# A change to a kernel

A Trainium2 kernel in Tile for eight cores. Each change is traced through the code before it is run; then its result is given, and at the end why.

## The inputs

From the reference program:

~~~python
D_MODEL = 1024
BATCH = 1
SEQ = 512
DEPTH = 1
SSM_HEADS = 16
SSM_HEAD_DIM = 64
SSM_WIDTH = SSM_HEADS * SSM_HEAD_DIM
SSM_GROUPS = 2
SSM_STATE = 128
SSM_CONV = 4
SSM_CHUNK = 256
SSM_CONV_WIDTH = SSM_WIDTH + 2 * SSM_GROUPS * SSM_STATE
MLA_HEADS = 8
MLA_Q_RANK = 384
MLA_KV_RANK = 256
MLA_NOPE_DIM = 128
MLA_ROPE_DIM = 64
MLA_V_DIM = 128
MLA_WIDTH = MLA_HEADS * MLA_V_DIM
MIX_WIDTH = SSM_WIDTH + MLA_WIDTH
ATTN_BLOCK = 128
ROPE_THETA = 10000.0
IN_SPLITS = (SSM_WIDTH, SSM_CONV_WIDTH, SSM_HEADS, MLA_Q_RANK, MLA_KV_RANK, MLA_ROPE_DIM)
IN_WIDTH = sum(IN_SPLITS)
PEER_HEADS = 8
PEER_N_KEYS = 128
PEER_N_EXPERTS = PEER_N_KEYS ** 2
PEER_HALF_DIM = 128
PEER_TOPK = 16
PEER_TOKEN_BLOCK = 128
DEEPNORM_ALPHA = (2.0 * DEPTH) ** 0.25
DEEPNORM_BETA = (8.0 * DEPTH) ** -0.25
NORM_EPS = 1e-5
kernel_name = 'hybrid_ssd_mla_peer_block'
~~~

## The kernel

This version passes the check below. Parts that the changes do not touch are left out, as marked.

~~~python
import numpy as np
from concourse import mybir
import concourse.bass as bass
AL = mybir.AluOpType
AF = mybir.ActivationFunctionType
F32, F16, BF, I32 = mybir.dt.float32, mybir.dt.float16, mybir.dt.bfloat16, mybir.dt.int32
X = mybir.AxisListType.X
G8 = [list(range(8))]
ALPHA = 2.0 ** 0.25
EPS = 1e-5
# ... lines 11 to 19 stand in the diff
    import ml_dtypes
    f16 = np.zeros((128, 520), np.float16)
    p = np.arange(128)[:, None]
    f = np.arange(128)[None, :]
    f16[:, 0:128] = p == f
    f16[:, 128:256] = f >= p
    for e in range(2):
        f16[[e, 32 + e], 256 + e * 128:384 + e * 128] = 1
        f16[[e, 32 + e], 512 + e] = 1
        f16[64 + e, 514 + e] = 1
    f32 = np.zeros((128, 256), np.float32)
    f32[:, 0:128] = 0.5 * ((p % 64) == (f % 64))
    f32[:, 128:256] = np.broadcast_to(np.arange(128, dtype=np.int32)[None, :], (128, 128)).view(np.float32)
    half = 32
    inv = (10000.0 ** (-np.arange(half, dtype=np.float64) / half))
    ang = np.arange(512, dtype=np.float64)[None, :] * inv[:, None]
    cs = np.concatenate([np.cos(ang), np.cos(ang), -np.sin(ang), np.sin(ang)], 0).astype(np.float32)
    it = np.repeat(np.arange(128, dtype=np.float16), 16)
    it = np.broadcast_to(it[None, :], (128, 2048)).copy()
    bf = np.zeros((128, 512), np.float32)
    bf[:, 0:128] = p == f
    bf[:, 128:256] = 1.0
# ... lines 42 to 53 stand in the diff
    pid = nc.partition_id()
    grp = pid // 4
    with tc.sbuf_pool(name="big", bufs=1) as pool, tc.sbuf_pool(name="sm", bufs=1) as sm, \
            tc.psum_pool(name="ps", bufs=1) as psp:
        def T(name, shape, dt, off):
# ... lines 59 to 77 stand in the diff
        lnt = [[sm.tile([128, 512], BF, name=f"ln{a}{b}") for b in range(2)] for a in (2,)]
# ... lines 79 to 129 stand in the diff
        V_.memset(eps[:, 2:3], -0.5)
        V_.memset(eps[:, 3:4], 0.5)
        def rsq_pool(dst, var):
            P_.tensor_scalar(out=dst, in0=var, scalar1=EPS, scalar2=None, op0=AL.add)
            P_.tensor_tensor(out=dst, in0=dst, in1=eps[:, 2:3], op=AL.pow)
# ... lines 135 to 177 stand in the diff
        M = T("M", [128, 2, 1280], F16, A0 + 9216)
        cbT = T("cbT", [128, 1280], F16, C0 + 10368)
        xdt = T("xdt", [128, 8, 64], F16, C0 + 12928)
        yS = T("yS", [128, 512], F16, C0 + 13952)
        yf = T("yf", [128, 512], F16, C0 + 14976)
        Pm = T("Pm", [128, 4, 512], F16, L1 + 13312 + 9216)
# ... lines 184 to 191 stand in the diff
        acT = sm.tile([128, 20], F32, name="acT")
        nac = sm.tile([128, 8], F32, name="nac")
# ... lines 194 to 203 stand in the diff
            V_.tensor_tensor(out=tmp[:, 1, :], in0=o[64:128, :], in1=cs[64:128, :], op=AL.mult)
# ... lines 205 to 286 stand in the diff
                uu = T(f"u{j}", [128, 528], F16, C0 + j * 1056)
# ... lines 288 to 307 stand in the diff
                                     scalar1=acT[:, 4 * j + e:4 * j + e + 1], scalar2=0.0, op0=AL.subtract, op1=AL.min)
            for j in range(4):
                w = 512 - 128 * j
                S_.activation(dec[:, :, off[j]:off[j] + 128], seg[:, j, :, :], AF.Exp)
                for e in range(2):
# ... lines 313 to 353 stand in the diff
            V_.tensor_tensor(out=xdt[:].rearrange("p (j e) d -> p j e d", j=4), in0=xp[:].rearrange("p (j e d) -> p j e d", j=4, e=2),
                             in1=a4[:, :, 2:4].unsqueeze(3).to_broadcast([128, 4, 2, 64]), op=AL.mult)
            for j in range(4):
                o = ps((128, 512), F16)
                for i in range(j, 4):
                    T_.transpose(o[:, i * 128:(i + 1) * 128], Pm[:, i, j * 128:(j + 1) * 128], id16)
# ... lines 360 to 366 left out
                o = ps(tag="pj")
# ... lines 368 to 376 left out
            for j in range(4):
                T_.matmul(o[:, j * 128:512], Vt[:, j, :], PT[:, j, j * 128:512], start=(j == 0), stop=True,
                          skip_group_check=(j > 0))
            S_.copy(yM[:], o[:])
            cbm(3)
            for j in range(4):
                w = 512 - 128 * j
                for e in range(2):
                    T_.matmul(yp[e * 64:(e + 1) * 64, j * 128:512], xdt[:, 2 * j + e, :], M[:, e, off[j]:off[j] + w],
# ... lines 386 to 422 stand in the diff
        sqr = T("sqr", [128, 8, 64], BF, 68608)
        x2T = T("x2T", [128, 8, 64], F16, 69632)
        rsb = sm.tile([128, 64], F32, name="rsb")
        st2 = sm.tile([128, 3, 64], F32, name="st2")
        mr = sm.tile([128, 2, 64], F16, name="mr")
        rm = T("rm", [128, 8, 64], F16, 70656)
        pM, pS, pn = ps(tag="pj"), ps(tag="pj"), ps((128, 128))
# ... lines 430 to 434 left out
        V_.tensor_tensor(out=rm[:], in0=ho[:], in1=p3(pM), op=AL.add)
        V_.tensor_tensor(out=rSg[:], in0=rS[:], in1=gS[:], op=AL.mult)
        S_.activation(sqS[:], rS[:], AF.Square)
        for d in range(8):
            for R in range(8):
                T_.matmul(pS[:, d * 64:(d + 1) * 64], Wo[:, R, d * 128:(d + 1) * 128], rSg[:, R, :], start=(R == 0), stop=(R == 7))
# ... lines 441 to 446 stand in the diff
        V_.tensor_tensor(out=sqr[:], in0=r16[:], in1=r16[:], op=AL.mult)
        pm = ps((128, 128))
        for d in range(8):
            T_.matmul(pm[:, 0:64], onesbf, r16[:, d, :], start=(d == 0), stop=(d == 7))
        for d in range(8):
            T_.matmul(pm[:, 64:128], onesbf, sqr[:, d, :], start=(d == 0), stop=(d == 7))
        V_.tensor_scalar(out=mr[:, 0, :], in0=pm[:, 0:64], scalar1=1.0 / 1024, scalar2=None, op0=AL.mult)
        V_.tensor_tensor(out=st2[:, 0, :], in0=mr[:, 0, :], in1=mr[:, 0, :], op=AL.mult)
        V_.scalar_tensor_tensor(out=st2[:, 1, :], in0=pm[:, 64:128], scalar=1.0 / 1024, in1=st2[:, 0, :], op0=AL.mult, op1=AL.subtract)
        V_.tensor_tensor(out=r16[:], in0=r16[:], in1=bc8(mr[:, 0, :]), op=AL.subtract)
        S_.activation(st2[:, 2, :], st2[:, 1, :], AF.Ln, bias=eps[:, 0:1])
        S_.activation(mr[:, 1, :], st2[:, 2, :], AF.Exp, scale=-0.5)
        V_.tensor_tensor(out=r16[:], in0=r16[:], in1=gbm[:, 0], op=AL.mult)
        xa = [T(f"xa{h}", [128, 8, 256], F16, 32768 + 4096 * h) for h in range(2)]
        for h in range(2):
            sl = slice(4 * h, 4 * h + 4)
# ... lines 463 to 466 left out
        xk = lambda k: xa[k // 4][:, :, (k % 4) * 64:(k % 4 + 1) * 64]
        Vx = T("Vx", [128, 16, 1024], BF, C0)
        v = i_["v_table"][0].rearrange("(n p) d -> p n d", p=128)
        V_.tensor_copy(Vx[0:1, 0:16:8, 0:1], xa[1][0:1, 0:2, 0:1])
        for h in range(2):
            nc.sync.dma_start(out=Vx[:, h * 8:(h + 1) * 8, :], in_=v[:, h * 8:(h + 1) * 8, :])
# ... lines 473 to 478 stand in the diff
            for k in range(8):
                T_.matmul(o[:], Wq[:, k, h * 128:(h + 1) * 128], xk(k), start=(k == 0), stop=(k == 7))
            S_.copy(qT[:, h, :], o[:])
        x2 = sm.tile([128, 512], F16, name="x2")
        o = ps((128, 512), F16)
# ... lines 484 to 508 left out
        V_.tensor_scalar(out=tv[:].bitcast(I32), in0=t16_[:].bitcast(I32), scalar1=~0x7F, scalar2=None, op0=AL.bitwise_and)
        V_.tensor_scalar(out=ti[:, :, 0, :], in0=t16_[:, :, 0, :].bitcast(I32), scalar1=0x7F, scalar2=7,
                         op0=AL.bitwise_and, op1=AL.logical_shift_left)
        V_.tensor_scalar(out=ti[:, :, 1, :], in0=t16_[:, :, 1, :].bitcast(I32), scalar1=0x7F, scalar2=None, op0=AL.bitwise_and)
        V_.tensor_copy(nm[:, :, 0, :], tv[:, :, 0, 0:1])
        V_.tensor_scalar(out=nm[:, :, 1, :], in0=tv[:, :, 1, 0:1], scalar1=1.0, scalar2=None, op0=AL.add)
        V_.tensor_tensor(out=tv[:], in0=tv[:], in1=nm[:].to_broadcast([128, 4, 2, 16]), op=AL.subtract)
        NCD = 54
        cv = T("cv", [128, 4, NCD], F32, 50688)
# ... lines 518 to 532 left out
        V_.scalar_tensor_tensor(out=cv[:].bitcast(I32), in0=cv[:].bitcast(I32), scalar=~0x3FFF, in1=ci[:],
                                op0=AL.bitwise_and, op1=AL.bitwise_or)
# ... lines 535 to 544 left out
        V_.tensor_scalar(out=tw[:].bitcast(I32), in0=tt[:].bitcast(I32), scalar1=~0x3FFF, scalar2=None, op0=AL.bitwise_and)
        S_.activation(tw[:], tw[:], AF.Tanh, bias=eps[:, 3:4], scale=0.5)
        V_.tensor_scalar(out=ij[:, 0], in0=tt[:].bitcast(I32), scalar1=0x780, scalar2=7,
                         op0=AL.bitwise_and, op1=AL.logical_shift_right)
        V_.tensor_scalar(out=ij[:, 2], in0=tt[:].bitcast(I32), scalar1=0x3800, scalar2=11,
                         op0=AL.bitwise_and, op1=AL.logical_shift_right)
        V_.tensor_scalar(out=ij[:, 1], in0=tt[:].bitcast(I32), scalar1=0x7F, scalar2=None, op0=AL.bitwise_and)
# ... lines 552 to 555 left out
        V_.tensor_scalar(out=td[:], in0=tw[:], scalar1=-1.0, scalar2=1.0, op0=AL.mult, op1=AL.add)
        V_.reciprocal(td[:], td[:])
        V_.scalar_tensor_tensor(out=tw[:], in0=tw[:], scalar=1.0, in1=td[:], op0=AL.add, op1=AL.mult)
        V_.tensor_reduce(out=sme[:, :, 0], in_=tw[:], axis=X, op=AL.add)
        V_.reciprocal(sme[:, :, 1], sme[:, :, 0])
        V_.tensor_tensor(out=pkk[:, :, 2, 0:16], in0=tw[:], in1=sme[:, :, 1:2].to_broadcast([128, 4, 16]), op=AL.mult)
# ... lines 562 to 570 left out
        Gs = [T(f"Gs{c}", [128, 8, 16, 16], F16, 40960 + 4096 * c) for c in range(4)]
        Gr = [T(f"Gr{c}", [128, 8, 16, 16], F16, 57344 + 4096 * c) for c in range(4)]
        AS = T("AS", [128, 8, 16], F16, 73728)
        AR = T("AR", [128, 16, 16], F16, 73984)
        for c in range(4):
# ... lines 576 to 578 left out
            V_.tensor_tensor(out=AR[:], in0=iot16[:, 0:16, :], in1=bc(pg[0], 16), op=AL.is_equal)
            V_.tensor_tensor(out=AR[:], in0=AR[:], in1=bc(pg[2], 16), op=AL.mult)
            V_.tensor_tensor(out=AI[:, c].rearrange("p (s r) t -> p s r t", s=8), in0=AS[:].unsqueeze(2).to_broadcast([128, 8, 16, 16]),
                             in1=AR[:].unsqueeze(1).to_broadcast([128, 8, 16, 16]), op=AL.mult)
            for b in range(4):
# ... lines 584 to 590 stand in the diff
                                                     remote_sem=cc.sems[0], rearrange=A2A)
                cc.wait_inc(cc.sems[0], inc, acquire=[Gr[c][:]])
        hg = T("hg", [128, 16, 512], F16, C0 + 32768)
# ... lines 594 to 606 stand in the diff
        r3 = T("rr3", [128, 512], F32, 57344)
        ob = T("ob", [128, 2, 256], BF, 59392)
        st3 = sm.tile([128, 4, 6], F32, name="st3")
        fins = {}
        def vpart(d):
            o = ps(tag="pj")
# ... lines 613 to 616 left out
        def vsum(d):
            nh, c = d // 4, d % 4
            if nh == 0:
                fins[c] = ps((128, 128), tag="m")
            for R in range(8):
                T_.matmul(fins[c][nh * 64:(nh + 1) * 64, :], vr[d][:, R, :], id16, start=(R == 0), stop=(R == 7),
                          skip_group_check=True)
            if nh == 1:
                cs_ = slice(c * 128, (c + 1) * 128)
                V_.scalar_tensor_tensor(out=r3[:, cs_], in0=x2[:, cs_], scalar=ALPHA, in1=fins[c][:], op0=AL.mult, op1=AL.add)
                V_.bn_stats(st3[:, c, :], r3[:, cs_])
        order = [0, 4, 1, 5, 2, 6, 3, 7]
# ... lines 629 to 636 stand in the diff
        V_.bn_aggr(m2[:], st3[:])
        V_.scalar_tensor_tensor(out=m2[:, 1:2], in0=m2[:, 0:1], scalar=m2[:, 0:1], in1=m2[:, 1:2], op0=AL.mult, op1=AL.add)
        o = ps((128, 2), tag="s")
        T_.matmul(o[:], pav, m2[:], start=True, stop=True)
        V_.tensor_copy(q2[:, 0:2], o[:])
        V_.tensor_tensor(out=q2[:, 2:3], in0=q2[:, 0:1], in1=q2[:, 0:1], op=AL.mult)
        V_.tensor_tensor(out=q2[:, 1:2], in0=q2[:, 1:2], in1=q2[:, 2:3], op=AL.subtract)
        rsq_act(q2[:, 3:4], q2[:, 1:2])
        V_.scalar_tensor_tensor(out=r3[:], in0=r3[:], scalar=q2[:, 0:1], in1=lnt[0][0][:], op0=AL.subtract, op1=AL.mult)
# ... lines 646 to 655 left out
~~~

## The check

Each version is built for the chip and then run in the instruction-level simulator with its race detector on. The run must end, and the outputs must be finite and agree with the reference within bounds. A version can fail by a data race, a semaphore race, a deadlock, NaN or inf, wrong values, a read of memory that it has not written, or a refusal by the build. The simulator fills memory that was never written with NaN and refuses most reads of bytes that still belong to an earlier tile. Tile gives a tile its slot at its first write; tiles of one tag take their slots in the order in which the code first writes them, while other ready work may be reordered; a deadlock over slots is found when the kernel is built.

## Change 1, to the kernel above

~~~diff
--- before.py
+++ after.py
@@ -11,9 +11,9 @@
 def input_shard_spec():
     ax = ("core_a", "core_b", "hbm")
     return {
-        "u_table": (None, ax, None), "v_table": (None, ax, None),
+        "x": (None, ax, None), "u_table": (None, ax, None), "v_table": (None, ax, None),
         "w_q_b": (None, None, ax), "w_kv_b": (None, None, ax),
-        "a_log": (None, ax), "dt_bias": (None, ax), "d_skip": (None, ax),
+        "a_log": (None, ax), "d_skip": (None, ax),
         "w_query": (None, None, ax), "sub_keys": (None, ax, None, None, None),
     }
 def tables():
@@ -42,12 +42,18 @@
     bf[:, 256:384] = np.where(f > p, -1e30, 0.0)
     for e in range(2):
         bf[e, 384:512] = (np.arange(128) // 64) == e
-    return f16, f32, cs, it, bf.astype(ml_dtypes.bfloat16)
+    sel = np.zeros((128, 8, 66), np.float16)
+    for r in range(8):
+        for e in range(2):
+            for c in (e, 64 + e):
+                sel[[64 + 2 * r + e, 96 + 2 * r + e], r, c] = 1
+    return sel.reshape(128, 528), f16, f32, cs, it, bf.astype(ml_dtypes.bfloat16)
 def kernel(tc, ins, outs):
     nc = tc.nc
     V_, S_, T_, P_ = nc.vector, nc.scalar, nc.tensor, nc.gpsimd
     i_ = {k: ins[k] for k in ins}
-    t16, t32, tcs, tit, tbf = tables()
+    tsel, t16, t32, tcs, tit, tbf = tables()
+    dsel = nc.inline_tensor(tsel, "csel")
     dbf = nc.inline_tensor(tbf, "cbf")
     d16, d32 = nc.inline_tensor(t16, "c16"), nc.inline_tensor(t32, "c32")
     dcs, dit = nc.inline_tensor(tcs, "ccs"), nc.inline_tensor(tit, "cit")
@@ -59,19 +65,23 @@
             return pool.tile(shape, dt, name=name, offset=off)
         def ps(shape=(128, 512), dt=F32, tag="m"):
             return psp.tile(list(shape), dt, name="ps_" + tag, tag=tag, bufs={"m": 4, "pj": 3, "s": 1}[tag])
-        xt = T("xt", [128, 4, 1024], BF, 40960)
-        ht = T("ht", [128, 4, 1024], F16, 49152)
-        hT = T("hT", [128, 8, 512], F16, 57344)
+        xt = T("xt", [64, 1024], BF, 40960)
+        ht = T("ht", [64, 1024], F16, 43008)
+        hx = [T(f"hx{h}", [128, 8, 256], F16, 57344 + 4096 * h) for h in range(2)]
         wm = T("wm", [128, 8, 512], BF, 65536)
-        wl = T("wl", [128, 8, 706], BF, 73728)
-        UT = T("UT", [128, 8, 2048], BF, 0)
+        wl = T("wl", [128, 8, 720], BF, 73728)
+        UT = T("UT", [128, 16, 8, 128], BF, 0)
         Wo = T("Wo", [128, 16, 1024], BF, 86016)
         C0 = 118784
         c16 = sm.tile([128, 520], F16, name="c16t")
         c32 = sm.tile([128, 256], F32, name="c32t")
-        rows = sm.tile([28, 128], BF, name="rows")
-        rowa = sm.tile([32, 128], BF, name="rowa")
-        hd = sm.tile([2, 4], BF, name="hd")
+        rows = sm.tile([13, 128], BF, name="rows")
+        rowc = sm.tile([15, 128], BF, name="rowc")
+        rowa = sm.tile([16, 128], BF, name="rowa")
+        rowb = sm.tile([16, 128], BF, name="rowb")
+        hd = sm.tile([80, 4], BF, name="hd")
+        selt = sm.tile([128, 66], F16, name="selt")
+        skn = sm.tile([128, 2, 128], BF, name="skn")
         subkT = sm.tile([128, 256], BF, name="subkT")
         Wq = T("Wq", [128, 8, 256], BF, 78848)
         cbf = sm.tile([128, 512], BF, name="cbft")
@@ -79,51 +89,62 @@
         wqb = T("wqb", [128, 3, 256], BF, 32768)
         wkb = T("wkb", [128, 2, 256], BF, 34304)
         cst = T("cst", [128, 512], F32, 35328)
+        cso = sm.tile([128, 64], F32, name="cso")
         S_.preload_act_table_set("natural_log_exp_and_others")
-        x = i_["x"][0]
         w_in = i_["w_in"][0].rearrange("(k p) n -> p k n", p=128)
-        for i in range(4):
-            nc.sync.dma_start(out=xt[:, i, :], in_=x[i * 128:(i + 1) * 128, :])
-        for j, n in enumerate(["dt_bias", "a_log", "d_skip"]):
-            P_.dma_start(out=hd[:, j:j + 1], in_=i_[n].rearrange("o h -> h o"))
+        nc.sync.dma_start(out=xt[:], in_=i_["x"][0])
         S_.dma_start(out=c16[:], in_=d16[:, :])
+        nc.sync.dma_start(out=wl[:, :, 0:400], in_=w_in[:, :, 2560:2960])
+        nc.sync.dma_start(out=wl[:, :, 400:720], in_=w_in[:, :, 2960:3280])
         S_.dma_start(out=cbf[:], in_=dbf[:, :])
         S_.dma_start(out=rowa[0:8, :], in_=i_["ln_in_g"].rearrange("(k p) -> k p", p=128))
         S_.dma_start(out=rowa[8:16, :], in_=i_["ln_in_b"].rearrange("(k p) -> k p", p=128))
-        nc.sync.dma_start(out=wl[:, :, 0:704], in_=w_in[:, :, 2576:3280])
-        nc.sync.dma_start(out=wl[:, :, 704:706], in_=w_in[:, :, bass.ds(pid * 2 + 2560, 2)])
-        for n, (a, k) in {"q_norm_g": (0, 3), "kv_norm_g": (3, 2), "ssm_norm_g": (5, 8)}.items():
-            P_.dma_start(out=rows[a:a + k, :], in_=i_[n].rearrange("o (k p) -> (o k) p", p=128))
+        P_.dma_start(out=rows[0:3, :], in_=i_["q_norm_g"].rearrange("o (k p) -> (o k) p", p=128))
+        P_.dma_start(out=rows[3:5, :], in_=i_["kv_norm_g"].rearrange("o (k p) -> (o k) p", p=128))
+        P_.dma_start(out=hd[64:80, 0:1], in_=i_["dt_bias"].rearrange("o h -> h o"))
+        for j, n in ((1, "a_log"), (2, "d_skip")):
+            P_.dma_start(out=hd[0:2, j:j + 1], in_=i_[n].rearrange("o h -> h o"))
+        nc.sync.dma_start(out=rows[5:13, :], in_=i_["ssm_norm_g"].rearrange("o (k p) -> (o k) p", p=128))
+        def load_wm(j, o):
+            nc.sync.dma_start(out=wm[:, :, j * 128:(j + 1) * 128], in_=w_in[:, :, bass.ds(o, 128)])
+        load_wm(0, pid * 128 + 1024)
         cw, cb = i_["conv_w"][0], i_["conv_b"]
         for j, o in enumerate([pid * 128, grp * 128 + 1024, grp * 128 + 1280]):
-            nc.sync.dma_start(out=rows[13 + 4 * j:17 + 4 * j, :], in_=cw[:, bass.ds(o, 128)])
-            nc.sync.dma_start(out=rows[25 + j:26 + j, :], in_=cb[:, bass.ds(o, 128)])
-        for j, n in enumerate(["ln_mix_g", "ln_mix_b"]):
-            P_.dma_start(out=rowa[16 + 8 * j:24 + 8 * j, :], in_=i_[n].rearrange("o (k p) -> (o k) p", p=128))
-        nc.sync.dma_start(out=cst[:], in_=dcs[:, :])
-        for j, o in enumerate([pid * 128 + 1024, grp * 128 + 2048, grp * 128 + 2304, pid * 128]):
-            nc.sync.dma_start(out=wm[:, :, j * 128:(j + 1) * 128], in_=w_in[:, :, bass.ds(o, 128)])
+            nc.sync.dma_start(out=rowc[4 * j:4 * j + 4, :], in_=cw[:, bass.ds(o, 128)])
+            nc.sync.dma_start(out=rowc[12 + j:13 + j, :], in_=cb[:, bass.ds(o, 128)])
+        nc.sync.dma_start(out=cso[:], in_=dcs[:, bass.ds(pid * 64, 64)])
+        load_wm(1, grp * 128 + 2048)
+        load_wm(2, grp * 128 + 2304)
+        load_wm(3, pid * 128)
         wq_ = i_["w_q_b"][0].rearrange("(k p) n -> p k n", p=128)
         nc.sync.dma_start(out=wqb[:, :, 0:192], in_=wq_)
         nc.sync.dma_start(out=wkb[:], in_=i_["w_kv_b"][0].rearrange("(k p) n -> p k n", p=128))
+        nc.sync.dma_start(out=selt[:], in_=dsel[:, bass.ds(pid * 66, 66)])
+        nc.sync.dma_start(out=cst[:], in_=dcs[:, :])
+        for j, n in enumerate(["ln_mix_g", "ln_mix_b"]):
+            nc.sync.dma_start(out=rowb[8 * j:8 * j + 8, :], in_=i_[n].rearrange("o (k p) -> (o k) p", p=128))
         nc.sync.dma_start(out=c32[:], in_=d32[:, :])
-        u = i_["u_table"][0]
+        wo = i_["w_out"][0].rearrange("(k p) n -> p k n", p=128)
+        for h in (2, 3, 0, 1):
+            nc.sync.dma_start(out=Wo[:, 4 * h:4 * h + 4, :], in_=wo[:, 4 * h:4 * h + 4, :])
+        u = i_["u_table"][0].rearrange("(n p) (k e) -> p n k e", p=128, e=128)
         for i in range(4):
-            nc.sync.dma_start_transpose(out=UT[:, :, i * 512:(i + 1) * 512], in_=u[i * 512:(i + 1) * 512, :])
-        sk = i_["sub_keys"][0, 0].rearrange("h n d -> (h n) d")
-        nc.sync.dma_start_transpose(out=subkT[:], in_=sk)
-        wo = i_["w_out"][0].rearrange("(k p) n -> p k n", p=128)
-        for h in (1, 0):
-            nc.sync.dma_start(out=Wo[:, 8 * h:8 * h + 8, :], in_=wo[:, 8 * h:8 * h + 8, :])
+            nc.sync.dma_start(out=UT[:, 4 * i:4 * i + 4], in_=u[:, 4 * i:4 * i + 4])
         nc.sync.dma_start(out=Wq[:], in_=i_["w_query"][0].rearrange("(k p) n -> p k n", p=128))
+        nc.sync.dma_start(out=skn[:], in_=i_["sub_keys"][0, 0].rearrange("h n d -> n h d"))
+        for b, n in enumerate("gb"):
+            for nh in range(2):
+                nc.sync.dma_start(out=lnt[0][b][nh * 64:(nh + 1) * 64, :],
+                                  in_=i_[f"ln_ffn_{n}"][0, nh * 512:(nh + 1) * 512].partition_broadcast(64))
         id16, mask01 = c16[:, 0:128], c16[:, 128:256]
         idbf, onesbf, mnb = cbf[:, 0:128], cbf[:, 128:256], cbf[:, 256:384]
         pav, iot = c32[:, 0:128], c32[:, 128:256].bitcast(I32)
         selB, s4, selh = c16[0:66, 256:512], c16[0:66, 512:516], cbf[0:2, 384:512]
         NOS = mybir.DependencyInfo(mybir.DependencyClass.NoSync, mybir.DependencyReason.DATA)
-        def table_after(name, inst):
+        def table_after(name, *insts):
             t = S_.preload_act_table_set(name)
-            tc.add_manual_dep(t.ins, inst.ins.name, NOS, reason="table set")
+            for inst in insts:
+                tc.add_manual_dep(t.ins, inst.ins.name, NOS, reason="table set")
         eps = sm.tile([128, 4], F32, name="eps")
         V_.memset(eps[:, 0:1], EPS)
         V_.memset(eps[:, 1:2], 1.0)
@@ -135,43 +156,51 @@
         def rsq_act(dst, var, scale=1.0):
             S_.activation(dst, var, AF.Ln, bias=eps[:, 0:1], scale=scale)
             S_.activation(dst, dst, AF.Exp, scale=-0.5)
+        def exch(pairs, kind):
+            with tc.collective(replica_groups=G8, shared_outs=[d[:] for d, _, _ in pairs], sems=1) as cc:
+                inc = 0
+                for d, s, pat in pairs:
+                    inc += cc.remote_dma_broadcast_einops(d[:], s, remote_sem=cc.sems[0], **{kind: pat})
+                cc.wait_inc(cc.sems[0], inc, acquire=[d[:] for d, _, _ in pairs])
+        def exch2(pairs, kind):
+            with tc.collective(replica_groups=G8, shared_outs=[d[:] for d, _, _ in pairs], sems=len(pairs)) as cc:
+                incs = [cc.remote_dma_broadcast_einops(d[:], a, remote_sem=cc.sems[n], **{kind: pat})
+                        for n, (d, a, pat) in enumerate(pairs)]
+                for n, (d, a, pat) in enumerate(pairs):
+                    cc.wait_inc(cc.sems[n], incs[n], acquire=[d[:]])
         A0 = 40960
         L0 = C0 + 17024
         L1 = L0 + 13312
         warm = T("warm", [128, 512], F16, L1)
-        P_.memset(warm[:], 0.0)
+        V_.memset(warm[:], 0.0)
         D0 = L1 + 13312
         ah = T("ah", [66, 512], F16, D0 + 6144)
-        P_.memset(ah[:], 0.0)
-        st = sm.tile([128, 4, 2, 6], F32, name="st")
-        mv = sm.tile([128, 4, 4], F32, name="mv")
-        for i in range(4):
-            if i != 1:
-                for b in range(2):
-                    V_.bn_stats(st[:, i, b, :], xt[:, i, b * 512:(b + 1) * 512])
-                V_.bn_aggr(mv[:, i, 0:2], st[:, i, :, :])
-            else:
-                S_.activation(ht[:, i, :], xt[:, i, :], AF.Copy, scale=1.0 / 1024, accum_out=mv[:, i, 0:1])
-                S_.activation(ht[:, i, :], xt[:, i, :], AF.Square, scale=1.0 / 32, accum_out=mv[:, i, 1:2])
-                V_.tensor_tensor(out=mv[:, i, 3:4], in0=mv[:, i, 0:1], in1=mv[:, i, 0:1], op=AL.mult)
-                V_.tensor_tensor(out=mv[:, i, 1:2], in0=mv[:, i, 1:2], in1=mv[:, i, 3:4], op=AL.subtract)
-            rsq_act(mv[:, i, 2:3], mv[:, i, 1:2])
-            V_.tensor_scalar(out=ht[:, i, :], in0=xt[:, i, :], scalar1=mv[:, i, 0:1], scalar2=mv[:, i, 2:3],
-                             op0=AL.subtract, op1=AL.mult)
-        hdf = sm.tile([2, 4], F32, name="hdf")
+        st = sm.tile([64, 2, 6], F32, name="st")
+        mv = sm.tile([64, 4], F32, name="mv")
+        for b in range(2):
+            V_.bn_stats(st[:, b, :], xt[:, b * 512:(b + 1) * 512])
+        V_.bn_aggr(mv[:, 0:2], st[:])
+        S_.activation(mv[:, 2:3], mv[:, 1:2], AF.Ln, bias=eps[0:64, 0:1])
+        S_.activation(mv[:, 2:3], mv[:, 2:3], AF.Exp, scale=-0.5)
+        for b in range(2):
+            V_.tensor_scalar(out=ht[:, b * 512:(b + 1) * 512], in0=xt[:, b * 512:(b + 1) * 512], scalar1=mv[:, 0:1],
+                             scalar2=mv[:, 2:3], op0=AL.subtract, op1=AL.mult)
+        hdf = sm.tile([80, 4], F32, name="hdf")
         aneg = sm.tile([2, 1], F32, name="aneg")
+        hTo = sm.tile([128, 8, 64], F16, name="hTo")
         diag = T("diag", [128, 12, 128], F16, C0 + 3200)
-        lat = T("lat", [128, 5, 512], F16, L0)
-        r2 = T("r2", [128, 2, 512], F16, L0 + 5120)
-        sq = [T(f"sq{k}", [128, 512], BF, L0 + 7168 + 1024 * k) for k in range(5)]
-        qp = T("qp", [128, 512], F16, L1)
-        kp = T("kp", [128, 512], F16, L1 + 1024)
+        lg = T("lg", [128, 8, 384], F16, L0)
+        lo = T("lo", [128, 6, 64], F16, L0 + 6144)
+        sql = T("sql", [128, 5, 64], BF, L0 + 6912)
+        rl = T("rl", [128, 2, 64], F32, L0 + 7552)
+        kt = T("kt", [64, 2, 64], F32, L0 + 8064)
+        dq = [T(f"dq{k}", [80, 64], F32, L0 + 8576 + 256 * k) for k in range(3)]
+        qp = T("qp", [128, 512], F16, L1 + 1024)
         qn = T("qn", [128, 512], F16, L1 + 2048)
         kn = T("kn", [128, 512], F16, L1 + 3072)
         Vt = T("Vt", [128, 4, 128], F16, L1 + 4096)
-        rt = [T(f"rt{k}", [64, 2, 512], F16, L1 + 5120 + 2048 * k) for k in range(2)]
-        lnr = T("lnr", [128, 512], F32, L1 + 9216)
-        dv, dm, dtt = [T(n, [2, 512], F32, D0 + 2048 * i) for i, n in enumerate(["dv", "dm", "dtt"])]
+        rt = T("rt", [64, 2, 512], F16, L1 + 5120)
+        dv, dm = [T(n, [2, 512], F32, D0 + 2048 * i) for i, n in enumerate(["dv", "dm"])]
         acu = T("acu", [2, 512], F32, D0 + 7168)
         seg = T("seg", [128, 4, 2, 128], F32, A0)
         dec = T("dec", [128, 2, 1280], F16, A0 + 4096)
@@ -184,8 +213,10 @@
         PT = T("PT", [128, 4, 512], F16, L1 + 17408 + 9216)
         yM = T("yM", [128, 512], F16, L1 + 9216)
         sz = T("sz", [128, 512], F16, C0 + 9344)
-        vec = sm.tile([128, 28], F32, name="vec")
-        veca = sm.tile([128, 32], F32, name="veca")
+        vec = sm.tile([128, 13], F32, name="vec")
+        vecc = sm.tile([128, 15], F32, name="vecc")
+        veca = sm.tile([128, 16], F32, name="veca")
+        vecb = sm.tile([128, 16], F32, name="vecb")
         gbm = sm.tile([128, 2, 8, 64], F16, name="gbm")
         gS = sm.tile([128, 8, 64], F16, name="gS")
         ho = sm.tile([128, 8, 64], F16, name="ho")
@@ -194,10 +225,12 @@
         stat = sm.tile([128, 4, 4], F32, name="stat")
         SC = 192.0 ** -0.5
         off = [0, 512, 896, 1152]
+        hk = lambda k: hx[k // 4][:, :, (k % 4) * 64:(k % 4 + 1) * 64]
+        lk = lambda j: lg[:, :, j * 64:(j + 1) * 64]
         def proj(w, m=128):
             o = ps((m, 512), tag="pj")
             for k in range(8):
-                T_.matmul(o[:], w(k), hT[:, k, :], start=(k == 0), stop=(k == 7))
+                T_.matmul(o[:], w(k), hk(k), start=(k == 0), stop=(k == 7))
             return o
         def rope(o, dst, tmp, cs):
             V_.tensor_tensor(out=tmp[:, 0, :], in0=o[0:64, :], in1=cs[0:64, :], op=AL.mult)
@@ -205,82 +238,74 @@
             V_.tensor_tensor(out=dst[0:64, :], in0=tmp[:, 0, :], in1=tmp[:, 1, :], op=AL.add)
         with tc.manual_schedule(engines={mybir.EngineType.PE}):
             wps = ps(tag="s")
-            for i in range(16):
+            for i in range(11):
                 T_.matmul(wps[:], warm[:, 0:128], warm[:], start=True, stop=True)
-            rbf = ps((128, 32), BF)
-            T_.transpose(rbf[:, 0:16], rowa[0:16, :], idbf[0:16, 0:16])
-            V_.tensor_copy(veca[:, 0:16], rbf[:, 0:16])
-            pts = [ps((128, 512), F16) for k in range(3)]
-            for i in range(4):
-                for k in range(3):
-                    T_.transpose(pts[k][:, i * 128:(i + 1) * 128], ht[:, i, k * 128:(k + 1) * 128], id16)
+            rbf = ps((128, 16), BF)
+            T_.transpose(rbf[:], rowa[:], idbf[0:16, 0:16])
+            V_.tensor_copy(veca[:], rbf[:])
+            pt = ps((128, 512), F16)
             for k in range(8):
-                if k < 3:
-                    pt = pts[k]
+                T_.transpose(pt[:, k * 64:(k + 1) * 64], ht[:, k * 128:(k + 1) * 128], id16[0:64, 0:64])
+            for k in range(8):
+                if k < 4:
+                    V_.tensor_scalar(out=hTo[:, k, :], in0=pt[:, k * 64:(k + 1) * 64], scalar1=veca[:, k:k + 1],
+                                     scalar2=veca[:, 8 + k:9 + k], op0=AL.mult, op1=AL.add)
                 else:
-                    pt = ps((128, 512), F16)
-                    for i in range(4):
-                        T_.transpose(pt[:, i * 128:(i + 1) * 128], ht[:, i, k * 128:(k + 1) * 128], id16)
-                if k % 2:
-                    S_.activation(hT[:, k, :], pt[:], AF.Identity, bias=veca[:, 8 + k:9 + k], scale=veca[:, k:k + 1])
-                else:
-                    V_.tensor_scalar(out=hT[:, k, :], in0=pt[:], scalar1=veca[:, k:k + 1], scalar2=veca[:, 8 + k:9 + k],
-                                     op0=AL.mult, op1=AL.add)
-            kdp = proj(lambda kk: wl[:, kk, 640:706], 66)
-            S_.copy(dv[:], kdp[64:66, :])
-            V_.tensor_copy(hdf[:, 0:3], hd[:, 0:3])
-            S_.activation(aneg[:], hdf[:, 1:2], AF.Exp)
+                    S_.activation(hTo[:, k, :], pt[:, k * 64:(k + 1) * 64], AF.Identity, bias=veca[:, 8 + k:9 + k],
+                                  scale=veca[:, k:k + 1])
+            exch2([(hx[h], hTo[:, 4 * h:4 * h + 4].rearrange("p d t -> p (d t)"), "R p f -> S p R f") for h in range(2)],
+                  "repeat")
+            V_.memset(lo[64:128, 5, :], 0.0)
+            V_.memset(ah[:], 0.0)
+            V_.memset(qp[64:128, :], 0.0)
+            V_.memset(dm[:], 1.0)
+            rbf = ps((128, 13), BF)
+            T_.transpose(rbf[:], rows[:], idbf[0:13, 0:13])
+            V_.tensor_copy(vec[:], rbf[:])
+            pl = ps((128, 6, 64))
+            for (c, r0, m) in ((656, 0, 64), (0, 64, 16)):
+                for k in range(8):
+                    T_.matmul(pl[r0:r0 + m, 5, :], wl[:, k, c:c + m], hTo[:, k, :], start=(k == 0), stop=(k == 7))
+            for j in range(5):
+                for k in range(8):
+                    T_.matmul(pl[:, j, :], wl[:, k, 16 + j * 128:144 + j * 128], hTo[:, k, :], start=(k == 0), stop=(k == 7))
+            V_.tensor_copy(hdf[64:80, 0:1], hd[64:80, 0:1])
+            V_.tensor_copy(hdf[0:2, 1:2], hd[0:2, 1:2])
+            S_.activation(sql[:, 0:3], pl[:, 0:3, :], AF.Square, scale=384.0 ** -0.5)
+            S_.activation(sql[:, 3:5], pl[:, 3:5, :], AF.Square, scale=256.0 ** -0.5)
+            V_.tensor_tensor(out=lo[:, 0:5], in0=pl[:, 0:5, :], in1=vec[:, 0:5].unsqueeze(2).to_broadcast([128, 5, 64]), op=AL.mult)
+            pss = ps((128, 2, 64))
+            for g, (a, b) in enumerate([(0, 3), (3, 5)]):
+                for k in range(a, b):
+                    T_.matmul(pss[:, g, :], onesbf, sql[:, k, :], start=(k == a), stop=(k == b - 1))
+            S_.activation(rl[:], pss[:], AF.Ln, bias=eps[:, 0:1])
+            S_.activation(rl[:], rl[:], AF.Exp, scale=-0.5)
+            D_ = slice(64, 80)
+            V_.tensor_scalar(out=dq[0][D_], in0=pl[D_, 5, :], scalar1=hdf[D_, 0:1], scalar2=None, op0=AL.add)
+            S_.activation(dq[1][D_], dq[0][D_], AF.Abs)
+            S_.activation(dq[1][D_], dq[1][D_], AF.Exp, scale=-1.0)
+            S_.activation(dq[1][D_], dq[1][D_], AF.Ln, bias=eps[D_, 1:2])
+            V_.tensor_tensor(out=kt[:, 0, :], in0=pl[0:64, 5, :], in1=cso[0:64, :], op=AL.mult)
+            V_.tensor_tensor(out=kt[0:32, 1, :], in0=pl[32:64, 5, :], in1=cso[96:128, :], op=AL.mult)
+            V_.tensor_tensor(out=kt[32:64, 1, :], in0=pl[0:32, 5, :], in1=cso[64:96, :], op=AL.mult)
+            V_.tensor_tensor(out=lo[0:64, 5, :], in0=kt[:, 0, :], in1=kt[:, 1, :], op=AL.subtract)
+            V_.scalar_tensor_tensor(out=dq[2][D_], in0=dq[0][D_], scalar=0.0, in1=dq[1][D_], op0=AL.max, op1=AL.add)
+            V_.tensor_copy(lo[D_, 5, :], dq[2][D_])
+            V_.tensor_tensor(out=lo[96:112, 5, :], in0=dq[2][D_], in1=lo[D_, 5, :], op=AL.subtract)
+            V_.tensor_tensor(out=lo[:, 0:3], in0=lo[:, 0:3], in1=rl[:, 0:1, :].to_broadcast([128, 3, 64]), op=AL.mult)
+            V_.tensor_tensor(out=lo[:, 3:5], in0=lo[:, 3:5], in1=rl[:, 1:2, :].to_broadcast([128, 2, 64]), op=AL.mult)
+            exch([(lg, lo[:].rearrange("p j t -> p (j t)"), "R p f -> S p R f")], "repeat")
+            S_.activation(aneg[:], hdf[0:2, 1:2], AF.Exp)
             V_.tensor_scalar(out=aneg[:], in0=aneg[:], scalar1=-1.0, scalar2=None, op0=AL.mult)
-            V_.tensor_scalar(out=dv[:], in0=dv[:], scalar1=hdf[:, 0:1], scalar2=None, op0=AL.add)
-            S_.activation(dm[:], dv[:], AF.Abs)
-            S_.activation(dm[:], dm[:], AF.Exp, scale=-1.0)
-            S_.activation(dm[:], dm[:], AF.Ln, bias=eps[0:2, 1:2])
-            V_.scalar_tensor_tensor(out=dtt[:], in0=dv[:], scalar=0.0, in1=dm[:], op0=AL.max, op1=AL.add)
-            V_.tensor_scalar(out=dv[:], in0=dtt[:], scalar1=aneg[:], scalar2=None, op0=AL.mult)
-            S_.copy(ah[64:66, :], dtt[:])
-            P_.memset(dm[:], 1.0)
-            V_.tensor_tensor_scan(acu[:], dm[:], dv[:], 0.0, AL.mult, AL.add)
-            V_.tensor_copy(ah[0:2, :], acu[:])
-            V_.tensor_tensor(out=ah[32:34, :], in0=acu[:], in1=ah[0:2, :], op=AL.subtract)
-            P_.tensor_copy(wqb[:, :, 192:224], wqb[:, :, 160:192])
-            P_.tensor_copy(wqb[:, :, 224:256], wqb[:, :, 128:160])
-            rbf = ps((128, 28), BF)
-            T_.transpose(rbf[:], rows[:], idbf[0:28, 0:28])
-            V_.tensor_copy(vec[:], rbf[:])
-            P_.memset(qp[64:128, :], 0.0)
-            P_.memset(kp[64:128, :], 0.0)
+            rbf = ps((128, 15), BF)
+            T_.transpose(rbf[:], rowc[:], idbf[0:15, 0:15])
+            V_.tensor_copy(vecc[:], rbf[:])
             for j in range(12):
-                P_.tensor_scalar(out=diag[:, j, :], in0=id16, scalar1=vec[:, 13 + j:14 + j], scalar2=None, op0=AL.mult)
-            for g, (lo, hi, n) in enumerate([(0, 3, 384.0), (3, 5, 256.0)]):
-                for k in range(lo, hi):
-                    o = proj(lambda kk: wl[:, kk, k * 128:(k + 1) * 128])
-                    S_.activation(sq[k][:], o[:], AF.Square)
-                    V_.tensor_scalar(out=lat[:, k, :], in0=o[:], scalar1=vec[:, k:k + 1], scalar2=None, op0=AL.mult)
-                ss = ps(tag="m")
-                for k in range(lo, hi):
-                    T_.matmul(ss[:], onesbf, sq[k][:], start=(k == lo), stop=(k == hi - 1))
-                S_.activation(lnr[:], ss[:], AF.Ln, bias=eps[:, 0:1], scale=1.0 / n)
-                S_.activation(r2[:, g, :], lnr[:], AF.Exp, scale=-0.5)
-                for k in range(lo, hi):
-                    V_.tensor_tensor(out=lat[:, k, :], in0=lat[:, k, :], in1=r2[:, g, :], op=AL.mult)
-            V_.tensor_tensor(out=rt[0][:, 0, :], in0=kdp[0:64, :], in1=cst[0:64, :], op=AL.mult)
-            V_.tensor_tensor(out=rt[0][0:32, 1, :], in0=kdp[32:64, :], in1=cst[96:128, :], op=AL.mult)
-            V_.tensor_tensor(out=rt[0][32:64, 1, :], in0=kdp[0:32, :], in1=cst[64:96, :], op=AL.mult)
-            V_.tensor_tensor(out=kp[0:32, :], in0=rt[0][0:32, 0, :], in1=rt[0][0:32, 1, :], op=AL.subtract)
-            V_.tensor_tensor(out=kp[32:64, :], in0=rt[0][32:64, 0, :], in1=rt[0][32:64, 1, :], op=AL.subtract)
-            tp = ps((128, 20))
-            for j in range(4):
-                T_.matmul(tp[:, 4 * j:4 * j + 4], ah[:, j * 128:(j + 1) * 128], s4, start=True, stop=True)
-            T_.matmul(tp[:, 16:17], selh, hd[:, 2:3], start=True, stop=True)
-            V_.tensor_copy(acT[:, 0:17], tp[:, 0:17])
-            a4 = acT[:, 0:16].rearrange("p (j f) -> p j f", f=4)
-            dsk = acT[:, 16:17]
-            V_.tensor_scalar(out=nac[:].rearrange("p (j f) -> p j f", f=2), in0=a4[:, :, 0:2], scalar1=-1.0, scalar2=None, op0=AL.mult)
-            acB = []
-            for e in range(2):
-                o = ps(tag="m")
-                T_.matmul(o[:], selB[:, e * 128:(e + 1) * 128], ah[:], start=True, stop=True)
-                acB.append(o)
+                V_.tensor_scalar(out=diag[:, j, :], in0=id16, scalar1=vecc[:, j:j + 1], scalar2=None, op0=AL.mult)
+            V_.tensor_copy(wqb[:, :, 192:224], wqb[:, :, 160:192])
+            V_.tensor_copy(wqb[:, :, 224:256], wqb[:, :, 128:160])
+            V_.tensor_scalar(out=ho[:], in0=hTo[:], scalar1=ALPHA, scalar2=None, op0=AL.mult)
+            V_.tensor_copy(gS[:], vec[:, 5:13].unsqueeze(2).to_broadcast([128, 8, 64]))
             conv = []
             def conv_in(j):
                 o = proj(lambda k: wm[:, k, j * 128:(j + 1) * 128])
@@ -288,20 +313,68 @@
                 P_.memset(uu[:, 0:3], 0.0)
                 S_.copy(uu[:, 3:515], o[:])
                 conv.append(uu)
+            act, silus = [], []
+            def conv_out(j):
+                o = ps(tag="pj")
+                for t in range(4):
+                    T_.matmul(o[:], diag[:, j * 4 + t, :], conv[j][:, t:t + 512], start=(t == 0), stop=(t == 3))
+                a = T(f"cv{j}", [128, 512], F16, C0 + 6272 + 1024 * j)
+                silus.append(S_.activation(a[:], o[:], AF.Silu, bias=vecc[:, 12 + j:13 + j]))
+                act.append(a)
             conv_in(0)
+            conv_in(1)
+            conv_in(2)
+            pd = ps((66, 512))
+            T_.matmul(pd[:], selt[:], lk(5), start=True, stop=True)
+            V_.tensor_scalar(out=dv[:], in0=pd[0:2, :], scalar1=aneg[:], scalar2=None, op0=AL.mult)
+            S_.copy(ah[64:66, :], pd[64:66, :])
+            V_.tensor_tensor_scan(acu[:], dm[:], dv[:], 0.0, AL.mult, AL.add)
+            V_.tensor_copy(ah[0:2, :], acu[:])
+            V_.tensor_tensor(out=ah[32:34, :], in0=acu[:], in1=ah[0:2, :], op=AL.subtract)
+            oq = ps()
+            for k in range(3):
+                T_.matmul(oq[:], wqb[:, k, 128:256], lk(k), start=(k == 0), stop=(k == 2))
+            rope(oq, qp, rt, cst)
             o = ps()
             for k in range(3):
-                T_.matmul(o[:], wqb[:, k, 128:256], lat[:, k, :], start=(k == 0), stop=(k == 2))
-            rope(o, qp, rt[1], cst)
-            o = ps()
-            for k in range(3):
-                T_.matmul(o[:], wqb[:, k, 0:128], lat[:, k, :], start=(k == 0), stop=(k == 2))
+                T_.matmul(o[:], wqb[:, k, 0:128], lk(k), start=(k == 0), stop=(k == 2))
             S_.copy(qn[:], o[:])
-            conv_in(1)
             o = ps()
             for k in range(2):
-                T_.matmul(o[:], wkb[:, k, 0:128], lat[:, 3 + k, :], start=(k == 0), stop=(k == 1))
+                T_.matmul(o[:], wkb[:, k, 0:128], lk(3 + k), start=(k == 0), stop=(k == 1))
             S_.copy(kn[:], o[:])
+            conv_out(0)
+            conv_out(1)
+            zp = proj(lambda k: wm[:, k, 384:512])
+            silus.append(S_.activation(sz[:], zp[:], AF.Silu))
+            conv_out(2)
+            table_after("natural_log_exp_and_others", *silus)
+            xsT, BT, CT = act
+            tp = ps((128, 20))
+            for j in range(4):
+                T_.matmul(tp[:, 4 * j:4 * j + 4], ah[:, j * 128:(j + 1) * 128], s4, start=True, stop=True)
+            T_.matmul(tp[:, 16:17], selh, hd[0:2, 2:3], start=True, stop=True)
+            V_.tensor_copy(acT[:, 0:17], tp[:, 0:17])
+            a4 = acT[:, 0:16].rearrange("p (j f) -> p j f", f=4)
+            dsk = acT[:, 16:17]
+            V_.tensor_scalar(out=nac[:].rearrange("p (j f) -> p j f", f=2), in0=a4[:, :, 0:2], scalar1=-1.0, scalar2=None, op0=AL.mult)
+            acB = []
+            for e in range(2):
+                o = ps(tag="pj")
+                T_.matmul(o[:], selB[:, e * 128:(e + 1) * 128], ah[:], start=True, stop=True)
+                acB.append(o)
+            for i in (3, 2, 1, 0):
+                w = 128 * (i + 1)
+                o = ps()
+                sl = slice(i * 128, (i + 1) * 128)
+                T_.matmul(o[:, 0:w], qn[:, sl], kn[:, 0:w], start=True, stop=False)
+                T_.matmul(o[:, i * 128:w], idbf, mnb, start=False, stop=True, skip_group_check=True)
+                T_.matmul(o[:, 0:w], qp[:, sl], lg[:, 0:2 * i + 2, 320:384], start=False, stop=True)
+                V_.tensor_reduce(out=stat[:, i, 0:1], in_=o[:, 0:w], axis=X, op=AL.max)
+                V_.tensor_scalar(out=stat[:, i, 1:2], in0=stat[:, i, 0:1], scalar1=-SC, scalar2=None, op0=AL.mult)
+                S_.activation(Pm[:, i, 0:w], o[:, 0:w], AF.Exp, bias=stat[:, i, 1:2], scale=SC, accum_out=stat[:, i, 2:3])
+                V_.reciprocal(stat[:, i, 3:4], stat[:, i, 2:3])
+                V_.tensor_scalar(out=Pm[:, i, 0:w], in0=Pm[:, i, 0:w], scalar1=stat[:, i, 3:4], scalar2=None, op0=AL.mult)
             for e in range(2):
                 for j in range(4):
                     V_.tensor_scalar(out=seg[:, j, e, :], in0=acB[e][:, j * 128:(j + 1) * 128],
@@ -313,41 +386,12 @@
                     if w > 128:
                         S_.activation(dec[:, e, off[j] + 128:off[j] + w], acB[e][:, (j + 1) * 128:512], AF.Exp,
                                       bias=nac[:, 2 * j + e:2 * j + e + 1])
-            for i in (3, 2, 1, 0):
-                w = 128 * (i + 1)
-                o = ps()
-                sl = slice(i * 128, (i + 1) * 128)
-                T_.matmul(o[:, 0:w], qn[:, sl], kn[:, 0:w], start=True, stop=False)
-                T_.matmul(o[:, i * 128:w], idbf, mnb, start=False, stop=True, skip_group_check=True)
-                T_.matmul(o[:, 0:w], qp[:, sl], kp[:, 0:w], start=False, stop=True)
-                V_.tensor_reduce(out=stat[:, i, 0:1], in_=o[:, 0:w], axis=X, op=AL.max)
-                V_.tensor_scalar(out=stat[:, i, 1:2], in0=stat[:, i, 0:1], scalar1=-SC, scalar2=None, op0=AL.mult)
-                S_.activation(Pm[:, i, 0:w], o[:, 0:w], AF.Exp, bias=stat[:, i, 1:2], scale=SC, accum_out=stat[:, i, 2:3])
-                V_.reciprocal(stat[:, i, 3:4], stat[:, i, 2:3])
-                V_.tensor_scalar(out=Pm[:, i, 0:w], in0=Pm[:, i, 0:w], scalar1=stat[:, i, 3:4], scalar2=None, op0=AL.mult)
-            conv_in(2)
             o = ps()
             for j in range(4):
                 for k in range(2):
-                    T_.matmul(o[:, j * 128:(j + 1) * 128], lat[:, 3 + k, j * 128:(j + 1) * 128], wkb[:, k, 128:256],
+                    T_.matmul(o[:, j * 128:(j + 1) * 128], lg[:, 2 * j:2 * j + 2, (3 + k) * 64:(4 + k) * 64], wkb[:, k, 128:256],
                               start=(k == 0), stop=(k == 1))
-            S_.copy(Vt[:], o[:].rearrange("p (a b) -> p a b", b=128))
-            act = []
-            def conv_out(j):
-                o = ps(tag="pj")
-                for t in range(4):
-                    T_.matmul(o[:], diag[:, j * 4 + t, :], conv[j][:, t:t + 512], start=(t == 0), stop=(t == 3))
-                a = T(f"cv{j}", [128, 512], F16, C0 + 6272 + 1024 * j)
-                last = S_.activation(a[:], o[:], AF.Silu, bias=vec[:, 25 + j:26 + j])
-                act.append(a)
-                return last
-            conv_out(0)
-            conv_out(1)
-            zp = proj(lambda k: wm[:, k, 384:512])
-            conv_out(2)
-            xsT, BT, CT = act
-            last = S_.activation(sz[:], zp[:], AF.Silu)
-            table_after("natural_log_exp_and_others", last)
+            V_.tensor_copy(Vt[:], o[:].rearrange("p (a b) -> p a b", b=128))
             xp = ps((128, 512), F16)
             for j in range(4):
                 T_.transpose(xp[:, j * 128:(j + 1) * 128], xsT[:, j * 128:(j + 1) * 128], id16)
@@ -386,37 +430,23 @@
                               start=(j == 0), stop=True, skip_group_check=(j > 0))
             V_.scalar_tensor_tensor(out=yf[:], in0=xsT[:], scalar=dsk, in1=yp[:], op0=AL.mult, op1=AL.add)
             V_.tensor_tensor(out=yS[:], in0=yf[:], in1=sz[:], op=AL.mult)
-            rbf = ps((128, 32), BF)
-            T_.transpose(rbf[:], rowa[:], idbf[0:32, 0:32])
-            S_.copy(veca[:, 16:32], rbf[:, 16:32])
-        P_.tensor_scalar(out=ho[:], in0=hT[:, :, bass.ds(pid * 64, 64)], scalar1=ALPHA, scalar2=None, op0=AL.mult)
-        P_.tensor_copy(gS[:], vec[:, 5:13].unsqueeze(2).to_broadcast([128, 8, 64]))
-        P_.tensor_copy(gbm[:], veca[:, 16:32].rearrange("p (a b) -> p a b", a=2).unsqueeze(3).to_broadcast([128, 2, 8, 64]))
-        for b, n in enumerate("gb"):
-            for nh in range(2):
-                P_.dma_start(out=lnt[0][b][nh * 64:(nh + 1) * 64, :],
-                             in_=i_[f"ln_ffn_{n}"][0, nh * 512:(nh + 1) * 512].partition_broadcast(64))
-        def exch(pairs, kind):
-            with tc.collective(replica_groups=G8, shared_outs=[d[:] for d, _, _ in pairs], sems=1) as cc:
-                inc = 0
-                for d, s, pat in pairs:
-                    inc += cc.remote_dma_broadcast_einops(d[:], s, remote_sem=cc.sems[0], **{kind: pat})
-                cc.wait_inc(cc.sems[0], inc, acquire=[d[:] for d, _, _ in pairs])
-        def exch2(pairs, kind):
-            with tc.collective(replica_groups=G8, shared_outs=[d[:] for d, _, _ in pairs], sems=len(pairs)) as cc:
-                incs = [cc.remote_dma_broadcast_einops(d[:], a, remote_sem=cc.sems[n], **{kind: pat})
-                        for n, (d, a, pat) in enumerate(pairs)]
-                for n, (d, a, pat) in enumerate(pairs):
-                    cc.wait_inc(cc.sems[n], incs[n], acquire=[d[:]])
+            rbf = ps((128, 16), BF)
+            T_.transpose(rbf[:], rowb[:], idbf[0:16, 0:16])
+            V_.tensor_copy(vecb[:], rbf[:])
+            V_.tensor_copy(gbm[:], vecb[:].rearrange("p (a b) -> p a b", a=2).unsqueeze(3).to_broadcast([128, 2, 8, 64]))
         rS = T("rS", [128, 8, 64], F16, L1 + 10240)
         rM = T("rM", [128, 8, 64], F16, L1 + 11264)
-        V_.tensor_copy(rS[0:1, 0, 0:8], UT[0:1, 0, 0:2048:256])
-        V_.tensor_copy(rS[0:1, 0, 8:16], subkT[0:1, 0:8])
-        V_.tensor_copy(rM[0:1, 0, 0:8], UT[0:1, 0, 0:2048:256])
-        V_.tensor_copy(rM[0:1, 0, 8:16], subkT[0:1, 0:8])
         A2A = "R p S f -> S p R f"
         exch([(rM, yM[:].rearrange("p (s f) -> p s f", s=8), A2A)], "rearrange")
         exch([(rS, yS[:].rearrange("p (s f) -> p s f", s=8), A2A)], "rearrange")
+        def u_tr(n):
+            o = ps((128, 8, 128), BF)
+            for k in range(8):
+                T_.transpose(o[:, k, :], UT[:, n, k, :], idbf)
+            if n % 2:
+                S_.copy(UT[:, n], o[:])
+            else:
+                V_.tensor_copy(UT[:, n], o[:])
         sqS = T("sqS", [128, 8, 64], BF, 65536)
         rSg = T("rSg", [128, 8, 64], F16, 66560)
         r16 = T("r16", [128, 8, 64], F16, 67584)
@@ -441,6 +471,8 @@
             if d == 3:
                 for R in range(8):
                     T_.matmul(pn[:, 0:64], onesbf, sqS[:, R, :], start=(R == 0), stop=(R == 7))
+        for n in range(3):
+            u_tr(n)
         rsq_act(rsb[:], pn[:, 0:64], 1.0 / 1024)
         V_.tensor_tensor(out=r16[:], in0=p3(pS), in1=bc8(rsb[:]), op=AL.mult)
         V_.tensor_tensor(out=r16[:], in0=r16[:], in1=rm[:], op=AL.add)
@@ -473,6 +505,12 @@
         E0 = C0 + 49152
         iot16 = T("iot16", [128, 128, 16], F16, E0)
         nc.sync.dma_start(out=iot16[:], in_=dit[:, :].rearrange("p (n t) -> p n t", t=16))
+        o = ps((128, 256), BF)
+        for h in range(2):
+            T_.transpose(o[:, h * 128:(h + 1) * 128], skn[:, h, :], idbf)
+        V_.tensor_copy(subkT[:], o[:])
+        for n in range(3, 16):
+            u_tr(n)
         qT = T("qT", [128, 2, 512], F16, E0 + 4096)
         for h in range(2):
             o = ps()
@@ -584,7 +622,11 @@
                 o = ps()
                 for t in range(4):
                     T_.matmul(o[:, t * 128:(t + 1) * 128], BJ[:, c, :, b * 4 + t], AI[:, c, :, b * 4 + t], start=True, stop=True)
-                S_.copy(Gs[c][:, :, :, b * 4:b * 4 + 4], o[:].rearrange("p (t s i) -> p s i t", t=4, s=8))
+                dst, src = Gs[c][:, :, :, b * 4:b * 4 + 4], o[:].rearrange("p (t s i) -> p s i t", t=4, s=8)
+                if (c, b) in ((2, 3), (3, 0), (3, 2)):
+                    V_.tensor_copy(dst, src)
+                else:
+                    S_.copy(dst, src)
             with tc.collective(replica_groups=G8, shared_outs=[Gr[c][:]], sems=1) as cc:
                 inc = cc.remote_dma_broadcast_einops(Gr[c][:].rearrange("p s i t -> p s (i t)"),
                                                      Gs[c][:].rearrange("p s i t -> p s (i t)"),
@@ -594,13 +636,13 @@
         for i in range(16):
             o = ps(tag="pj")
             for k in range(8):
-                T_.matmul(o[:], UT[:, k, i * 128:(i + 1) * 128], xk(k), start=(k == 0), stop=(k == 7))
+                T_.matmul(o[:], UT[:, i, k, :], xk(k), start=(k == 0), stop=(k == 7))
             last = S_.activation(hg[:, i, :], o[:], AF.Gelu)
-        for cs_ in ((0, 1, 2), (3,)):
-            for g in range(4):
+        for i0, i1, cs_ in ((0, 12, (0, 1, 2)), (0, 12, (3,)), (12, 16, (0, 1, 2, 3))):
+            for i in range(i0, i1):
                 for c in cs_:
-                    h4 = hg[:, 4 * g:4 * g + 4, :].rearrange("p i (r t) -> p i r t", r=8)[:, :, :, c * 16:(c + 1) * 16]
-                    V_.tensor_tensor(out=h4, in0=h4, in1=Gr[c][:, :, 4 * g:4 * g + 4, :].rearrange("p r i t -> p i r t"), op=AL.mult)
+                    h3 = hg[:, i, :].rearrange("p (r t) -> p r t", r=8)[:, :, c * 16:(c + 1) * 16]
+                    V_.tensor_tensor(out=h3, in0=h3, in1=Gr[c][:, :, i, :], op=AL.mult)
         table_after("natural_log_exp_and_others", last)
         vs = T("vs", [128, 8, 8, 64], F16, 73728)
         vr = [T(f"vr{d}", [128, 8, 64], F16, E0 + 4096 + 1024 * d) for d in range(8)]
@@ -629,8 +671,9 @@
         with tc.manual_schedule(engines={mybir.EngineType.PE}):
             for n, d in enumerate(order):
                 vpart(d)
-                if n > 0:
-                    vsum(order[n - 1])
+                if n > 1:
+                    vsum(order[n - 2])
+            vsum(order[6])
             vsum(order[7])
         m2 = sm.tile([128, 2], F32, name="m2")
         q2 = sm.tile([128, 4], F32, name="q2")
~~~

### Trace

1. Hunks in order.
 - Shards: `x` becomes sharded by token, `dt_bias` whole.
 - Table `sel` is added. Tiles change: `xt`, `ht`, `hx`, `wl` (720 wide), `UT` as [128,16,8,128], row tiles split, `hd` 80 partitions.
 - Loads: reordered, and both `dma_start_transpose` calls go.
 - Scratch at L0, L1 and D0 is relaid. LayerNorm runs on 64 tokens, and `exch`/`exch2` are defined earlier.
 - Front end: gathers of `hx` and `lg`; latents, rope and dt per core.
 - `acB` moves to tag pj. Attention and conv are reordered.
 - The ordering copies into `rS`/`rM` go. `u_tr` and PE transposes of `skn` are added.
 - Gs evacuation is split, the hg product is regrouped, and `vsum` lags by two.

2. Offsets, in bytes. `xt` is 40960..43008, `ht` ..45056, `hx` 57344..65536, `wm` 65536..73728. `wl` is 8*720*2 = 11520, ending 85248, below `Wo` at 86016. It overlaps `Wq` (78848), as 706 columns did; `Wq`'s DMA must wait for the reads of `wl`. Do those reads need a later SP transfer? They need `c16`, `cbf`, `rowa`, `xt` and `wl`, and by the fixed PE order `rows`, all issued earlier or on ACT or GpSimd; no cycle.
 In L0: `lg` 0..6144, `lo` ..6912, `sql` ..7552, `rl` ..8064, `kt` ..8576, `dq` ..9344, inside 13312. In L1: `warm` 0..1024, `qp` 1024..2048, `qn`, `kn`, `Vt` to 5120, `rt` to 7168, `yM` 9216, `rS` 10240, `rM` 11264. Nothing collides.

3. Columns of `wl`. dt lies at 2560..2576 of `w_in`, so local 0..16; q 16..400; kv 400..656; rope 656..720. `(656, 0, 64), (0, 64, 16)` and `16 + j * 128` for j=0..4 (16, 144, 272, 400, 528) match.

4. Does `pl` lose partial sums? It takes 6*64*4 = 1536 bytes, one bank. Each group runs k=0..7 to its stop before the next begins. The Trainium skill's PSUM page says a first matmul clears bits and not data, so finished columns stay. Partitions 80..127 of slot 5 are unwritten; readers are `pl[0:64,5]`, halves of it and `pl[64:80,5]`. No unwritten read.

5. Is `lo` wholly written before it is sent? Slots 0:5 by the multiply; slot 5 rows 64..127 by the memset, then 64..79 and 96..111; rows 0..63 by the `kt` subtraction. Yes. The subtraction into 96..111 has both SBUF inputs starting at 64. The rope products pair PSUM with SBUF. Values: `kt[0:32,1]` = k2*sin, subtracted; `kt[32:64,1]` = k1*(-sin), subtracted. Correct rope.

6. Gathers. `hx[h]` [128,8,256] receives "R p f -> S p R f" with f=(d t). `hk(5)` is `hx[1][:, :, 64:128]`, shape [128,8,64], token = 64R+t, which is the shard order. `xk` already feeds matmul this shape against 512 columns. `lk(5)` is columns 320..384 of `lg`. In the scores, `lg[:, 0:2*i+2, 320:384]` has 64(2i+2)=128(i+1)=w columns. Its rows 64..127 carry dt, but `qp[64:128]` is zeroed and dt is finite; they add nothing.

7. dt. For rank r, `sel` has ones at 64+2r+e and 96+2r+e into columns e and 64+e, so `pd` gives high plus low part of heads 2r+e. `dsel[:, bass.ds(pid * 66, 66)]` takes the right block. `ah` is zeroed first, then rows 0:2, 32:34 and 64:66 are filled before `tp` and `acB`. `dm` holds 1.0 before the scan.

8. Slots in the fixed PE order. Tag m: rbf, pt, rbf, pl, then pss (first rbf), rbf (pt), pd, oq (on pl), qn, kn, tp, scores. Each predecessor's readers need only earlier PE work: pl is read by `sql`, `lo`, `kt` and `dq`, all before `lg`. Tag pj: three conv_in, conv_out 0 and 1, zp, conv_out 2, two `acB`. `acB` is freed by `seg` and `dec`, which need `acT`/`nac` only, so a later pj tile waits without a ring. Lines 360 to 376 are partly left out; no reliance on them.

9. Odd transposes: `ps((128, 13), BF)` and `ps((128, 15), BF)`. The skill's PSUM page says 2-byte transposes write in pairs, and an odd count zeroes the half-word after the last. That half-word, column 13 or 15, is unused, and two live PSUM tiles do not share a bank. Elements 0..12 are at unit step from an aligned start, so they land right. Whether a builder check dislikes the odd count is not shown.

10. `Vt` uses `lg[:, 2*j:2*j+2, ...]` as a stationary operand with two free dims, 2 by 64 at step 384. The Trainium skill's SBUF page describes operands as start address plus several step/count pairs, so it is encodable. Legality is not contradicted, though it is a new shape for that operand.

11. Removed copies into `rS`/`rM` read `UT` and `subkT`: they held the exchanges behind the crossbar transposes. With both transposing DMAs gone and none printed elsewhere, the skill's transpose-with-remote-write hang has nothing left to meet. `shared_outs` plus `acquire` order `rS`/`rM`, as they do for `Gr`, which has no local write either.

12. `u_tr`: block n holds rows p and columns (k e); the transpose gives [e, p] per k, 8*128*2 = 2048 bytes, one bank, copied back. The read `UT[:, i, k, :]` contracts e against `xk(k)` and yields 128 rows of block i. All n are covered (0..2, 3..15). Slots: `pn` plus three `u_tr` tiles fill m; `pm` takes `pn`'s after `rsq_act`, which depends on none of them. `subkT` gets h*128 blocks [d, n], the old layout.

13. Late parts. The hg product covers i 0..11 for c 0..2, then c 3, then i 12..15 for all c: once each. Gs copies on VectorE read PSUM fp32 and write SBUF. `vsum(order[n-2])` runs for n=2..7 (orders 0..5), then 6 and 7: all eight. At most four `fins` fit tag m.

14. Names: `ho` now comes from `hTo`, the core's own 64 tokens; `gS` uses `vec[:, 5:13]`; conv uses `vecc[:, j]` and `vecc[:, 12+j]`; `gbm` uses `vecb`. All have writers first. `sm` grows by about 2 KiB; its total cannot be formed from the printed lines.

15. No printed line fails. The riskiest accesses are the odd-count transposes and the two-dim stationary operand, either of which a builder check could refuse; the pair rule and operand encoding support both. The riskiest data path is slot 5 of `lg`, closed by the memset of `lo[64:128, 5, :]` and of `qp[64:128]`. The forecast is a pass, with refusal by the build as the main alternative.

Verdict before the run: it passes the check (chance of passing: 75 in 100).

### Result

The version was refused by the build.

~~~text
AssertionError: matmul: the stationary operand (lhsT) lowers to [[3072, 128], [384, 2], [1, 64]], which must be a [K, M] pattern with exactly one free dimension (got 3 dims including the partition dim); slice or rearrange lhsT so its free dims merge (the compiler back end: "RHS AP can only have one free dimension")
~~~

## Trying a fix

Step 10 saw this operand but let it pass. The message names a stationary operand `[[3072, 128], [384, 2], [1, 64]]`. `lg` is [128, 8, 384], so a row is 8 * 384 = 3072 elements, and `lg[:, 2 * j:2 * j + 2, (3 + k) * 64:(4 + k) * 64]` is two shards 384 apart, each 64 tokens wide. They cannot merge; `lat` held 128 adjacent tokens. The change set this off in the matmul that feeds `Vt`. A repair must give each stationary read one free dimension. One matmul per shard does: shard `2 * j + h` yields tokens for partitions `64 * h` to `64 * h + 63` of block j, with no extra tile or copy. The other printed uses of `lg` (`lk` and the score matmul) are moving operands, and `UT` and `skn` are read with one free dimension.

~~~diff
--- before.py
+++ after.py
@@ -389,7 +389,8 @@
             o = ps()
             for j in range(4):
-                for k in range(2):
-                    T_.matmul(o[:, j * 128:(j + 1) * 128], lg[:, 2 * j:2 * j + 2, (3 + k) * 64:(4 + k) * 64], wkb[:, k, 128:256],
-                              start=(k == 0), stop=(k == 1))
+                for h in range(2):
+                    for k in range(2):
+                        T_.matmul(o[h * 64:(h + 1) * 64, j * 128:(j + 1) * 128], lg[:, 2 * j + h, (3 + k) * 64:(4 + k) * 64],
+                                  wkb[:, k, 128:256], start=(k == 0), stop=(k == 1))
             V_.tensor_copy(Vt[:], o[:].rearrange("p (a b) -> p a b", b=128))
             xp = ps((128, 512), F16)
~~~

Each stationary read becomes 128 partitions by 64 adjacent elements. Sixteen matmuls replace eight; every pair over k closes before the next starts, and a start clears bits but keeps finished data. `pl` and `yp` already write from partition 64. All of `o` is written before the `Vt` copy, and no slot or byte is added. The refusal may have hidden a later fault, such as the odd-count transposes or a race around the new gathers. Chance of passing: 77 in 100.

The patched version passed the check.

The run confirms that one run of 64 columns per stationary read satisfies the build, and that values, races and the odd-count transposes then hold in the check; the patched version was not run on a chip. The patch cures the fault for the check. It adds no ordering and gives up only the single matmul per block and k: sixteen replace eight. The printed code shows no other place to mend.

## Why change 1 failed

The deciding rule is that a matmul's stationary operand must lower to exactly one free dimension; it comes from the message. The Trainium skill's SBUF page describes operands in general as several step/count pairs, and the build is narrower for this one. Before the change, `lat[:, 3 + k, j * 128:(j + 1) * 128]` met the rule: its 128 tokens lay side by side in one row.

On a chip. The build refuses this version, so no program exists and nothing reaches a chip.

The trace in hindsight. Step 10 went wrong. It found the exact operand, "2 by 64 at step 384", then closed it with "so it is encodable. Legality is not contradicted". A general statement about operand encoding was taken to cover the stationary side, and the absence of a contrary rule was taken as permission.

What should have given pause is printed. The replaced line had a single run. The multi-dim views `hk`, `lk` and `xk`, and `lg[:, 0:2 * i + 2, 320:384]` in the scores, are all moving operands, so they supported nothing about lhsT. Step 6's appeal to `xk` holds for that side only.

Step 15 named this operand among the possible refusals, yet forecast a pass. Its "No printed line fails" is false for the matmul that feeds `Vt`, and its claim that the operand encoding supports this operand repeats the error of step 10. Its other candidate, the odd-count transposes of step 9, was no fault for the check: the patched version keeps them unchanged and passes.

To carry over. When a change relays out a buffer that matmul reads, write out the step/count pairs of each lhsT slice and require that its free dims merge into one; a multi-dim moving operand elsewhere is no evidence for the stationary one.
